# A change to a kernel

A Trainium2 kernel in raw Bass. Each change is traced through the code before it is run; then its result is given, and at the end why.

## The inputs

From the reference program:

~~~python
D_MODEL = 1024
BATCH = 1
SEQ = 512
DEPTH = 2
N_A_LAYERS = DEPTH // 2
N_B_LAYERS = DEPTH - N_A_LAYERS
GDN_HEADS = 8
GDN_DK = 128
GDN_DV = 128
GDN_QK_WIDTH = GDN_HEADS * GDN_DK
GDN_V_WIDTH = GDN_HEADS * GDN_DV
GDN_CONV = 4
GDN_CHUNK = 64
GDN_IN_WIDTH = 2 * GDN_QK_WIDTH + 2 * GDN_V_WIDTH + 2 * GDN_HEADS
FOX_HEADS = 16
FOX_HD = 64
FOX_WIDTH = FOX_HEADS * FOX_HD
FOX_QBLOCK = 128
KV_WIDTH = 2 * FOX_WIDTH + FOX_HEADS
D_FF = int(math.ceil(8 * D_MODEL / 3 / 256) * 256)
RMS_EPS = 1e-6
DEPTH_2 = 1
CHUNK = 64
ROPE_THETA = 10000.0
NEG_INF = -1e30
A_HEADS = 8
A_HEAD_DIM = 64
A_WIDTH = A_HEADS * A_HEAD_DIM
IDX_HEADS = 8
IDX_DIM = 64
IDX_ROPE_DIM = 32
TOPK_MAX = 256
SPARSE_Q_BLOCK = 32
B_HEADS = 8
B_NOPE_DIM = 64
B_ROPE_DIM = 32
B_QK_DIM = B_NOPE_DIM + B_ROPE_DIM
B_V_DIM = 64
B_WIDTH = B_HEADS * B_V_DIM
Q_LORA = 384
KV_LORA = 256
DENSE_Q_BLOCK = 128
D_MIX = A_WIDTH + B_WIDTH
_drawn_inputs = setup_inputs
def setup_inputs(seed=0):
    out = dict(first_inputs(seed))
    for name, value in second_inputs(seed + 1).items():
        if name != "x":
            out[name + "_2"] = value
    return out
def setup_inputs(seed=0):
    import zlib
    import numpy as np
    out = dict(_drawn_inputs(seed))
    spreads = {}
    factors = {'norm_gain_2': 8.0,
     'a_q_norm_2': 8.0,
     'a_k_norm_2': 8.0,
     'b_q_latent_norm_2': 8.0,
     'b_kv_latent_norm_2': 8.0,
     'w_uq_2': 2.952,
     'b_q_norm_2': 8.0,
     'b_k_norm_2': 8.0}
    for name, (base, spread) in spreads.items():
        noise = np.random.default_rng([zlib.crc32(name.encode()), seed]).standard_normal(out[name].shape)
        drawn = base * np.exp(spread * noise) if base else spread * noise
        out[name] = __import__('jax').numpy.asarray(drawn.astype(out[name].dtype))
    for name, factor in factors.items():
        out[name] = (out[name] * factor).astype(out[name].dtype)
    return out
~~~

## The kernel

This version passes the check below. Parts that the changes do not touch are left out, as marked.

~~~python
import math
from contextlib import ExitStack
import numpy as np
import concourse.bass as bass
from concourse import mybir
F32 = mybir.dt.float32
F32R = mybir.dt.float32r
ALU = mybir.AluOpType
ACT = mybir.ActivationFunctionType
AX_X = mybir.AxisListType.X
P = 128
D = 1024
SEQ = 512
# ... lines 14 to 17 left out
FH, FD = 16, 64
# ... lines 19 to 54 left out
AT_GAIN = 112 * KB
AT_XN = 120 * KB
AT_JUNK = 128 * KB
AT_ARENA = 132 * KB
def program(nc, x_in, wpack, wba, wf, gains, convw, vecs, consts, masks, out):
    ctx = ExitStack()
    with ctx:
# ... lines 62 to 65 left out
        def sem(name):
            if name not in sems:
                sems[name] = ctx.enter_context(nc.semaphore(name))
            return sems[name]
# ... lines 70 to 125 left out
        class Norm:
            def __init__(self, turn, nth, nth_stat, g, x_ready, same=None, bank=lambda t: 2 * t):
                self.x0, self.s0, self.p0 = TT * nth, TT * nth_stat, 2 * TT * turn
                self.g, self.x_ready, self.same = g, x_ready, same
                self.ss, self.rt, self.r = (stat(TT) for _ in range(3)) if same is None else (None, None, same.r)
                self.T = Turn(turn, lambda t, k: xn[t % 2][:, k * P:(k + 1) * P],
                              lambda eng, t: eng.wait_ge(sem("norm_xn"), self.x0 + t + 1), bank)
# ... lines 133 to 167 left out
            def dve(self):
                for t in range(0, TT, 2):
                    self.dve_xn(t)
                    self.dve_xn(t + 1)
                    self.T.dve(t)
                    self.T.dve(t + 1)
# ... lines 174 to 178 left out
            def pe_head(self, n, row=None):
                t, T = nc.tensor, self.T
                T.tile_done(t, 1)
                feat_tile(n, 0, piece=True)
                feat_tile(n + 1, 0, halves=(0,), piece=True)
                T.pe_tile(2)
                T.pe_tile(3)
                feat_tile(n + 1, 0, halves=(1,))
# ... lines 187 to 189 left out
        class Turn:
            def __init__(self, nth, src, ready, bank=lambda t: 2 * t, order=(0, 1, 2, 3)):
                self.n0, self.src, self.ready, self.bank, self.order = 2 * TT * nth, src, ready, bank, order
            def pe_tile(self, t, before=None):
                self.ready(nc.tensor, t)
                if before:
                    before(nc.tensor, t)
# ... lines 197 to 201 left out
            def pe(self):
                for t in self.order:
                    self.pe_tile(t)
# ... lines 205 to 213 left out
            def dve(self, t):
                for half in range(2):
                    nc.vector.wait_ge(sem("turn_hi"), self.n0 + 2 * self.order.index(t) + half + 1)
                    o = (slice(None), slice(4 * half, 4 * half + 4), slice(t * P, (t + 1) * P))
                    nc.vector.tensor_tensor(hT_lo[o], PS[:, self.bank(t) + half, :].rearrange("p (k c) -> p k c", k=4),
                                            hT_hi[o].bitcast(F32), ALU.subtract).then_inc(sem("turn_lo"), 1)
# ... lines 220 to 229 left out
        class Mix:
            def __init__(self, nth, stage, nslots, g, x_in=None):
                self.x_in = x_in
                self.n0, self.m0 = TT * nth, (TT - 1) * nth
                self.b, self.ns, self.g = BASE[stage], nslots, g
                self.ss, self.rt, self.r = (stat(TT) for _ in range(3))
# ... lines 236 to 240 left out
            def pe_slot(self, n, first, final, lhi, llo, ready=None, tiles=range(TT), piece=False, halves=False, used=None):
                q = n % 2
                if halves:
                    self.pe_halves(n, lhi, llo, tiles[0])
                    return
                for t in tiles:
                    if ready:
                        ready(t)
                    for kk in range(2):
                        a, b = first and kk == 0, final and kk == 1
                        if piece:
# ... lines 252 to 255 left out
                        for half in range(2):
                            if piece and half:
# ... lines 258 to 265 left out
                    if t == tiles[-1] and (TT - 1 in tiles if used is None else used):
# ... lines 267 to 276 left out
            def pe_last(self, slot, turn=None):
                for m, t in ((0, 0), (0, 1), (1, 0), (1, 1), (0, 2), (1, 2), (0, 3)):
                    slot(m, [t])
# ... lines 280 to 282 left out
                slot(1, [3])
# ... lines 284 to 351 left out
        def feat_tile(n, t, row=None, halves=range(2), piece=False):
            q, ts = n % 2, slice(t * P, (t + 2) * P)
            for h in halves:
                for k in range(KT):
                    w = (slice(None), slice(k * 256 + h * P, k * 256 + (h + 1) * P))
                    o = PS[:, 2 * q + h, ts]
                    if piece and h == 0 and k % 2 == 0:
# ... lines 359 to 366 left out
        def tok_slot(n, k0, nk, cols, bank0, first, final, hi=None, lo=None, tiles=range(TT), piece=False, done=None, turned=0):
            hi, lo = hi or hT_hi, lo or hT_lo
            q = n % 2
            for t in tiles:
                for kk in range(nk):
                    w = (slice(None), slice(kk * cols, (kk + 1) * cols))
                    ts = slice(t * P, (t + 1) * P)
                    o = PS[:, bank0 + (t + turned) % 4, 0:cols]
                    if piece and t == 0:
# ... lines 376 to 378 left out
                    last = nc.tensor.matmul(o, lo[:, k0 + kk, ts], hi_of_slot(n)[w], start=False,
                                            stop=(final and kk == nk - 1))
            if tiles[-1] == TT - 1:
# ... lines 382 to 928 left out
        def gout_slot(m, tiles):
            if m < 2 or tiles[0]:
                low_ready(nc.tensor, BASE["gout"] + m)
            GOUT.pe_slot(BASE["gout"] + m, m == 0, m == 3, lambda kk, tt: hT_hi[:, 2 * m + kk, tt * P:(tt + 1) * P],
                         lambda kk, tt: hT_lo[:, 2 * m + kk, tt * P:(tt + 1) * P],
                         (lambda tt: GT.tile_done(nc.tensor, tt)) if m == 0 else None, tiles, m >= 2 and tiles[0] == 0)
        def pe_gdn():
# ... lines 936 to 1047 left out
            GOUT.pe_last(lambda m, tiles: gout_slot(2 + m, tiles), NF0.T)
# ... lines 1049 to 1214 left out
        class Ffn:
            def __init__(self, l, norm, mix, after):
                self.norm, self.mix, self.next = norm, mix, after
                self.b, self.c = BASE[f"fin{l}"], BASE[f"fout{l}"]
                self.p0, self.h0 = FT * l, NP * l
            def pe(self):
                t = nc.tensor
                self.norm.pe_head(self.b)
                def step(i):
                    for p in range(2):
                        low_ready(t, self.b + p, i)
                        t.wait_ge(sem("ffn_prod"), self.p0 + 2 * i + p - 1)
                        feat_slot((self.b + p) % 2)
                for p in range(2):
                    t.wait_ge(sem("ffn_prod"), self.p0 + p + 1)
                    feat_slot((self.b + p) % 2, self.b + 2 + p)
                with t.Fori(2, NP) as i:
                    step(i)
                def out(m, static, i=0, tiles=range(TT), piece=False):
                    if not piece:
                        low_ready(t, self.c + static, i)
                    t.wait_ge(sem("ffn_lo"), self.h0 + static + 1 + 2 * i)
                    q = static % 2
                    self.mix.pe_slot(self.c + static, m == 0, m == NP - 1,
                                     lambda kk, tt: ahi[q][:, kk, tt * P:(tt + 1) * P],
                                     lambda kk, tt: alo[q][:, kk, tt * P:(tt + 1) * P], free if m == 0 else None,
                                     tiles, piece)
                def free(tt):
                    if tt == 0:
                        t.wait_ge(sem("ffn_prod"), self.p0 + FT)
                out(0, 0, tiles=(2, 3, 0, 1))
                out(1, 1)
                with t.Fori(1, (NP - 3) // 2) as i:
                    out(-1, 0, i)
                    out(-1, 1, i)
                out(-1, NP - 3)
                self.mix.pe_last(lambda m, tiles: out(NP - 2 + m, NP - 2 + m, 0, tiles, m == 1 and tiles[0] == 0),
                                 self.next.T)
# ... lines 1253 to 1285 left out
            def dve(self):
                v = nc.vector
                def step(i):
                    for p in range(2):
                        v.wait_ge(sem("ffn_silu"), self.p0 + 2 * i + p + 1)
                        v.tensor_tensor(act_sb[:, bass.ds(2 * i + p, 1), :].rearrange("p a b -> p (a b)"), sil[p][:, :],
                                        PS[:, 2 * ((self.b + p) % 2) + 1, :], ALU.mult).then_inc(sem("ffn_prod"), 1)
                def low(static, i=0):
                    v.wait_ge(sem("ffn_hi"), self.h0 + static + 1 + 2 * i)
                    v.tensor_tensor(alo[static % 2][:, :, :], act_sb[:, bass.ds(2 * static + 4 * i, 2), :],
                                    ahi[static % 2][:, :, :].bitcast(F32), ALU.subtract).then_inc(sem("ffn_lo"), 1)
                with v.Fori(0, 5) as i:
                    step(i)
                v.wait_ge(sem("ffn_prod"), self.p0 + 4)
                low(0)
                low(1)
                with v.Fori(5, NP) as i:
                    step(i)
                v.wait_ge(sem("ffn_prod"), self.p0 + FT)
                with v.Fori(1, (NP - 1) // 2) as i:
                    low(0, i)
                    low(1, i)
                low(NP - 1)
                dve_chain(self.mix, self.next)
# ... lines 1310 to 1317 stand in the diff
                self.u0 = [2 * sum(len(x) for x in macros[:m]) for m in range(self.n + 1)]
                self.by = {e: [sum(e in c for c in copies[:m]) for m in range(self.n + 1)] for e in "av"}
                self.slabs = 1 + max(x[3] for x in macros[-1])
                self.begins = [min(m for m in range(self.n) if g in self.slabs_of(m)) for g in range(self.slabs)]
                self.ends = [max(m for m in range(self.n) if g in self.slabs_of(m)) for g in range(self.slabs)]
                self.nm, self.rs, self.ri = stat(8), stat(8 * self.slabs), stat(8 * self.slabs)
                self.z, self.end = {}, {}
                for names, count in ((("score", "max", "exp"), self.u0[-1]), (("turned",), 2 * self.n), (("pv",), self.n),
                                     (("pt_a",), self.by["a"][-1]), (("pt_v",), self.by["v"][-1]),
                                     (("ri", "rows", "sums", "spread", "final", "hi", "lo"), self.slabs)):
                    for x in names:
                        self.z[x] = before.end[x] if before else 0
                        self.end[x] = self.z[x] + count
            def slabs_of(self, m):
                return sorted({x[3] for x in self.macros[m]})
            def buffer(self, m):
                return self.p[m % 2]
            def ended(self, m):
                return [g for g in range(self.slabs) if self.ends[g] == m]
            def units(self, m):
                n = len(self.macros[m])
                return [(self.u0[m] + r * n + k, r, k) for r in range(2) for k in range(n)]
            def score(self, m, r, k):
                _, i, c, _, _ = self.macros[m][k]
                return PS[:, self.banks[m % 2][r], c:c + (i + 1) * P]
            def sums_bank(self, g):
                m = self.ends[g] + self.lag
                return PS[:, self.banks[m % 2][0] if m < self.n else self.turned[0], :]
            def pe_scores(self, m):
                t = nc.tensor
                if m >= 2:
                    t.wait_ge(sem("at_exp"), self.z["exp"] + self.u0[m - 1])
                    for g in self.ended(m - 2 - self.lag):
                        t.wait_ge(sem("at_spread"), self.z["spread"] + g + 1)
# ... lines 1352 to 1357 left out
            def pe_turn(self, m):
# ... lines 1359 to 1361 left out
                for r in range(2):
                    t.wait_ge(sem("at_exp"), self.z["exp"] + self.u0[m] + (r + 1) * len(self.macros[m]))
                    for j in range(TT):
                        last = t.transpose(PS[:, self.turned[r], j * P:(j + 1) * P], self.buffer(m)[:, r, j * P:(j + 1) * P], ident)
# ... lines 1366 to 1372 left out
            def pe_values(self, m):
# ... lines 1374 to 1378 left out
                for x, i, c, g, o in self.macros[m]:
                    for j in range(i + 1):
                        for r in range(2):
                            last = t.matmul(PS[64 * r:64 * r + 64, self.outs[g % 2], o * P:(o + 1) * P], self.value(x, r, j),
                                            self.pt[m % 2][:, r, c + j * P:c + (j + 1) * P], start=(j == 0), stop=(j == i))
                last.then_inc(sem("at_pv"), 1)
            def pe(self, begun, hooks):
                for m in range(self.n + 2):
                    if begun <= m < self.n:
                        self.pe_scores(m)
                    if m in hooks:
                        hooks[m]()
                    if 0 <= m - 1 < self.n:
                        self.pe_turn(m - 1)
                    for g in self.ended(m - 1 - self.lag):
                        if m <= self.n:
                            self.pe_sums(g)
                    if 0 <= m - 2 < self.n:
                        self.pe_values(m - 2)
                self.pe_sums(self.slabs - 1)
            def exp(self, m):
                a = nc.scalar
                for n, r, k in self.units(m):
                    _, i, c, g, o = self.macros[m][k]
                    a.wait_ge(sem("at_max"), self.z["max"] + self.u0[m] + (r + 1) * len(self.macros[m]))
                    if m >= 2:
                        a.wait_ge(sem("at_turned"), self.z["turned"] + 2 * (m - 2) + r + 1)
# ... lines 1406 to 1408 left out
            def copy_ready(self, eng, m, r):
                eng.wait_ge(sem("at_turned"), self.z["turned"] + 2 * m + r + 1)
                if m >= 2:
                    eng.wait_ge(sem("at_pv"), self.z["pv"] + m - 1)
            def act_copy(self, m):
                a = nc.scalar
                if self.copies[m] == "a":
                    self.copy_ready(a, m, 1)
                    a.activation(self.pt[m % 2][:, :, :], PS[:, self.turned[0]:self.turned[0] + 2, :], ACT.Copy).then_inc(sem("at_pt_a"), 1)
                if self.copies[m] == "av":
                    self.copy_ready(a, m, 0)
                    a.activation(self.pt[m % 2][:, 0, :], PS[:, self.turned[0], :], ACT.Copy).then_inc(sem("at_pt_a"), 1)
            def dve_copy(self, m):
                v = nc.vector
                if self.copies[m] == "v":
                    self.copy_ready(v, m, 1)
                    v.tensor_copy(self.pt[m % 2][:, :, :], PS[:, self.turned[0]:self.turned[0] + 2, :]).then_inc(sem("at_pt_v"), 1)
                if self.copies[m] == "av":
                    self.copy_ready(v, m, 1)
                    v.tensor_copy(self.pt[m % 2][:, 1, :], PS[:, self.turned[1], :]).then_inc(sem("at_pt_v"), 1)
            def act_high(self, g):
                a = nc.scalar
                a.wait_ge(sem("at_final"), self.z["final"] + g + 1)
                a.activation(hT_hi[:, self.feature(g), :], self.result[g % 2][:, :], ACT.Copy).then_inc(sem("at_hi"), 1)
            def act(self, begun):
                for m in range(self.n + 3 + self.lag):
# ... lines 1435 to 1438 left out
                    for g in self.ended(m - 3 - self.lag):
                        self.act_high(g)
            def dve_max(self, m):
                v = nc.vector
                for n, r, k in self.units(m):
                    x, i, _, _, _ = self.macros[m][k]
                    v.wait_ge(sem("at_score"), self.z["score"] + self.u0[m] + 2 * len(self.macros[m]) - 1 + r)
# ... lines 1446 to 1452 left out
            def dve_spread(self, g):
                v = nc.vector
                v.wait_ge(sem("at_sums"), self.z["sums"] + g + 1)
                if g:
                    v.wait_ge(sem("at_final"), self.z["final"] + g)
                v.tensor_copy(self.factor[:, :], self.sums_bank(g)).then_inc(sem("at_spread"), 1)
            def dve_final(self, g):
                v = nc.vector
                v.wait_ge(sem("at_spread"), self.z["spread"] + g + 1)
                v.wait_ge(sem("at_pv"), self.z["pv"] + self.ends[g] + 1)
                if g >= 2:
                    v.wait_ge(sem("at_lo"), self.z["lo"] + g - 1)
                v.tensor_tensor(self.result[g % 2][:, :], PS[:, self.outs[g % 2], :], self.factor[:, :], ALU.mult).then_inc(sem("at_final"), 1)
            def dve(self, begun, hooks={}):
                for m in range(self.n + 2 + self.lag):
                    if begun <= m < self.n:
                        self.dve_max(m)
# ... lines 1470 to 1482 stand in the diff
                        hooks[m]()
            def pool(self):
                for g in range(self.slabs):
                    self.pool_rows(g)
                    if g:
                        self.pool_low(g - 1)
                self.pool_low(self.slabs - 1)
            def pool_low(self, g):
                e = nc.gpsimd
                e.wait_ge(sem("at_hi"), self.z["hi"] + g + 1)
                x = self.feature(g)
                e.tensor_tensor(hT_lo[:, x, :], self.result[g % 2][:, :], hT_hi[:, x, :].bitcast(F32), ALU.subtract).then_inc(sem("at_lo"), 1)
        FP = FH // 2
        K2 = at("K2", AT_ARENA, [P, FP, SEQ])
        Q2 = at("Q2", AT_ARENA + 16 * KB, [P, FP, SEQ])
        fp = [at(f"fp{i}", AT_ARENA + 32 * KB + 4 * KB * i, [P, 2, SEQ]) for i in range(2)]
        fo_t = [at(f"fo_t{i}", AT_ARENA + 40 * KB + 2 * KB * i, [P, SEQ]) for i in range(2)]
# ... lines 1500 to 1502 left out
        fri = at("fri", AT_ARENA + 50 * KB, [P, SEQ])
        FV = at("FV", AT_ARENA + 64 * KB, [P, TT, D])
        fpt = [at(f"fpt{i}", AT_XN + 4 * KB * i, [P, 2, SEQ]) for i in range(2)]
# ... lines 1506 to 1514 left out
        class First(Couples):
            def pe_products(self, m):
                t = nc.tensor
                for k, (x, i, _, _, _) in enumerate(self.macros[m]):
                    for r in range(2):
                        h = slice(64 * r, 64 * r + 64)
                        t.matmul(self.score(m, r, k), Q2[h, x, i * P:(i + 1) * P], K2[h, x, 0:(i + 1) * P], start=True, stop=False)
                    for r in range(2):
                        h = slice(64 * r, 64 * r + 64)
                        t.matmul(self.score(m, r, k), sel[h, 2 * x + r:2 * x + r + 1].to_broadcast([64, P]), c2[h, 0:(i + 1) * P],
                                 start=False, stop=True).then_inc(sem("at_score"), 1)
            def value(self, x, r, j):
                return FV[:, j, (2 * x + r) * FD:(2 * x + r + 1) * FD]
            def mask(self, x, i):
                return mask_row(0, i)
            def row_tile(self, g, o):
                return frs[:, o, :, :].rearrange("p r d -> p (r d)")
            def feature(self, g):
                return g
            def pool_rows(self, g):
                e = nc.gpsimd
                e.wait_ge(sem("at_ri"), g + 1)
                if g:
                    e.wait_ge(sem("at_sums"), g)
                e.tensor_copy(frs.rearrange("p i r d -> p (i r) d"), bt(self.ri[:, 8 * g:8 * g + 8], [P, 8, FD])).then_inc(sem("at_rows"), 1)
        def couple_macros():
            macros = []
            for x in range(0, FP, 2):
# ... lines 1543 to 1550 stand in the diff
            for m in range(2, 4):
                nc.tensor.wait_ge(sem("heads_a"), h0 + m - 1)
                nc.tensor.wait_ge(sem("heads_v"), h0 + m - 1)
                feat_slot((b + m) % 2, b + m, start if m == 3 else None)
        def act_heads(stage, dst, scale, ms=range(4)):
            b = BASE[stage]
            for m in ms:
                nc.scalar.wait_ge(w_used, b + m + 1)
                nc.scalar.activation(dst[:, 2 * m, :], PS[:, 2 * ((b + m) % 2), :], ACT.Copy,
                                     scale=scale).then_inc(sem("heads_a"), 1)
                act_split(b + m + 2)
        def dve_heads(stage, dst, scale, ms=range(4)):
            b = BASE[stage]
            for m in ms:
                nc.vector.wait_ge(w_used, b + m + 1)
                nc.vector.tensor_scalar(dst[:, 2 * m + 1, :], PS[:, 2 * ((b + m) % 2) + 1, :],
                                        scale, None, ALU.mult).then_inc(sem("heads_v"), 1)
        def pe_fox_scores():
# ... lines 1569 to 1572 left out
            for m in range(2):
                FIRST.pe_scores(m)
        def pe_foxproj():
# ... lines 1576 to 1579 left out
            for m in range(2):
                tok_slot(b + m, 4 * m, 4, 512, 4, m == 0, m == 1, piece=True)
            t.wait_ge(sem("heads_a"), 4)
            t.wait_ge(sem("heads_v"), 4)
            tok_slot(b + 2, 0, 4, 512, 0, True, False, piece=True, turned=2)
            t.wait_ge(sem("fv"), 1)
            small_product(1, 4, "f_logits")
            tok_slot(b + 3, 4, 4, 512, 0, False, True, tiles=[0], piece=True, turned=2)
            turn_logits(6, 2)
            tok_slot(b + 3, 4, 4, 512, 0, False, True, tiles=[1], done="fv_half", turned=2)
# ... lines 1590 to 1592 left out
            tok_slot(b + 3, 4, 4, 512, 0, False, True, tiles=[2, 3], turned=2)
# ... lines 1594 to 1596 left out
            feat_tile(n, 0, piece=True)
# ... lines 1598 to 1603 left out
            feat_tile(n + 1, 0, halves=(0,), piece=True)
# ... lines 1605 to 1607 left out
            feat_tile(n + 1, 0, halves=(1,))
# ... lines 1609 to 1612 left out
        def act_foxproj():
# ... lines 1614 to 1643 left out
            for m in range(2):
                FIRST.exp(m)
            act_heads("fq", Q2, FD ** -0.5, range(3, 4))
        def dve_foxproj():
# ... lines 1648 to 1668 left out
            v.tensor_tensor(lf[:, :, :], fm[:, :, :], fln[:, :, :], ALU.subtract).then_inc(sem("lf"), 1)
            v.wait_ge(sem("c_high"), 1)
            v.scalar_tensor_tensor(out=c2[32:32 + FH, :], in0=PS[0:FH, 5, :], scalar=-1.0, in1=c2[0:FH, :].bitcast(F32),
                                   op0=ALU.mult, op1=ALU.subtract).then_inc(sem("c_low"), 1)
            for t in (2, 3):
                NQ.T.dve(t)
            dve_heads("fq", Q2, FD ** -0.5, range(3))
            for m in range(2):
                FIRST.dve_max(m)
            dve_heads("fq", Q2, FD ** -0.5, range(3, 4))
        def pe_fox():
            t = nc.tensor
            def last_heads():
                t.wait_ge(sem("heads_a"), 8)
                t.wait_ge(sem("heads_v"), 8)
            def slot(m, tiles, used=None):
                if m < 3 or tiles[0]:
                    low_ready(t, BASE["fo"] + m)
                FO.pe_slot(BASE["fo"] + m, m == 0, m == 3, lambda kk, tt: hT_hi[:, 2 * m + kk, tt * P:(tt + 1) * P],
                           lambda kk, tt: hT_lo[:, 2 * m + kk, tt * P:(tt + 1) * P],
                           lambda tt: t.wait_ge(sem("at_lo"), 2 * m + 2), tiles, m == 3 and tiles[0] == 0, used=used)
            def first_tile(tt, m):
                t.wait_ge(sem("at_exp"), FIRST.u0[m + 1])
                t.wait_ge(sem("at_spread"), FP - 1)
                slot(0, [tt], False)
            n = FIRST.n
            FIRST.pe(2, {2: last_heads, n: lambda: first_tile(1, n - 2), n + 1: lambda: first_tile(3, n - 1)})
            slot(1, [1], False)
            t.wait_ge(sem("at_spread"), FP)
            slot(0, [2], False)
            t.wait_ge(sem("at_final"), FP)
            slot(0, [0], True)
            slot(1, [3, 2, 0], True)
            FO.pe_last(lambda m, tiles: slot(2 + m, tiles), NF1.T)
        def act_rows(mix, stage, norm):
            for m in range(2):
                act_split(BASE[stage] + m + 2)
            act_split(BASE[stage] + 4)
            act_chain(mix, norm, BASE[stage] + 5)
        SLOTS_2 = [n for n, _ in SECOND]
        DENSE = ["cq", "qi", "uq0", "uq1", "qa", "ckv", "ka", "ukv0", "ukv1", "ga", "gb", "va"]
        COLS = {n: c1 - c0 for n, (c0, c1) in zip(["qi", "cq", "ckv", "qa", "ka", "va", "ga", "gb"], IN2_BLOCKS)}
        SLOT_OF = {n: BASE["in2"] + SLOTS_2.index(n) for n in SLOTS_2}
        TURNS = ["Tcq", "Tki", "Tqi", "Tckv", "Tqb0", "Tqb1", "Tqa", "Tka", "Tkb0", "Tkb1"]
        ROOTS = ["cq", "qb", "ckv", "qa", "ka", "kb"]
        SUMS = ["qb0", "qb1", "qa", "ka", "kb"]
        qa, ka, qi, va = (at(n, AT_ARENA + 8 * KB * i, [P, TT, AH, AD]) for i, n in enumerate(("qa", "ka", "qi", "va")))
# ... lines 1716 to 1731 left out
        apt = [at(f"apt{i}", AT_ARENA + 16 * KB + 4 * KB * i, [P, 2, SEQ]) for i in range(2)]
        gated = [at(f"gated{i}", AT_GAIN + 6 * KB + 2 * KB * i, [P, SEQ]) for i in range(2)]
        gates = at("gates", AT_GAIN + 10 * KB, [P, SEQ])
# ... lines 1735 to 1749 left out
        def dense(name, after=None):
# ... lines 1751 to 1757 left out
            for m in range(1 if name[0] == "u" else 2):
                for tt in range(TT):
                    if m == 0 and tt % 2 == 0 and s:
                        evac_done(t, DENSE[s - 1], tt // 2)
                    end = "pair" if tt == 1 and (m or name[0] == "u") else None
                    if name in ("uq0", "uq1"):
                        tok_slot(SLOT_OF[name], 0, 3, 384, 0, True, True, lat_hi, lat_lo, [tt], done=end)
                    elif name in ("ukv0", "ukv1"):
                        up_values(int(name[3]), tt, end)
                    else:
                        tok_slot(SLOT_OF[name] + m, 4 * m, 4, COLS[name], 0, m == 0, m == 1, tiles=[tt], piece=True, done=end)
                    if (m, tt) in after:
                        after[m, tt]()
        def up_values(half, tt, end):
            t, q = nc.tensor, SLOT_OF["ukv"] % 2
            for kk in range(2):
                w = (slice(None), slice(kk * D + 512 * half, kk * D + 512 * half + 512))
                ts = slice(tt * P, (tt + 1) * P)
                o = PS[:, tt, :]
# ... lines 1777 to 1781 left out
            elif tt == TT - 1:
# ... lines 1783 to 1844 left out
        def act_turned(name):
            a = nc.scalar
            a.wait_ge(sem("turned"), TURNS.index(name) + 1)
# ... lines 1848 to 1864 left out
        def pe_turned(name):
# ... lines 1866 to 1876 left out
            if name in ("Tcq", "Tckv"):
                src, first, nk = (cqb, 72, 3) if name == "Tcq" else (ckvb, 0, 2)
                for k in range(nk):
                    for tt in range(TT):
                        last = t.transpose(PS[:, 4 + k, tt * P:(tt + 1) * P], src[:, tt, first + k * P:first + (k + 1) * P], ident)
            elif name == "Tki":
                for tt in range(TT):
                    last = t.transpose(PS[:, 7, tt * P:(tt + 1) * P], kir[:, tt, :], ident)
            elif name in ("Tqi", "Tqa", "Tka"):
                src = {"Tqi": qi, "Tqa": qa, "Tka": ka}[name].rearrange("p t h c -> p t (h c)")
                for tt in range(TT):
                    for k in range(4):
                        last = t.transpose(PS[:, 4 + tt, k * P:(k + 1) * P], src[:, tt, k * P:(k + 1) * P], ident)
            else:
                src, q = {"q": qb, "k": kb}[name[1]], int(name[3])
                for tt in range(TT):
                    for j in range(4):
                        last = t.transpose(PS[0:BQ, 4 + tt, j * P:(j + 1) * P], src[:, tt, 4 * q + j, 0:BQ], ident)
            last.then_inc(sem("turned"), 1)
# ... lines 1896 to 2049 left out
        class Last(Couples):
            def pe_products(self, m):
                t = nc.tensor
                for k, (x, i, c, _, _) in enumerate(self.macros[m]):
                    for r in range(2):
                        o = self.score(m, r, k).rearrange("p (j c) -> p j c", c=P)
                        if x < 4:
                            last = t.matmul(o, qb[0:BQ, i, 2 * x + r, :], kb[0:BQ, 0:i + 1, 2 * x + r, :], start=True, stop=True)
                        else:
                            h, f = slice(64 * r, 64 * r + 64), slice((x - 4) * P, (x - 3) * P)
                            last = t.matmul(o, qaT[h, i, f], kaT[h, 0:i + 1, f], start=True, stop=True)
                        last.then_inc(sem("at_score"), 1)
            def buffer(self, m):
                return self.p[2 * (m // 10) + m % 2]
            def value(self, x, r, j):
                return vb[:, j, 2 * x + r, :] if x < 4 else va[:, j, 2 * (x - 4) + r, :]
            def mask(self, x, i):
                return mask_row(1, i) if x < 4 or i == 0 else topm[i - 1][:, 0:(i + 1) * P]
            def dve_max(self, m):
                if m == self.begins[4]:
                    nc.vector.wait_ge(sem("mask"), 3)
                Couples.dve_max(self, m)
            def gate(self, g):
                c = (g + 4) % 8 * P
                return slice(c, c + P)
            def row_tile(self, g, o):
                return gz[:, o, self.gate(g)]
            def feature(self, g):
                return (g + 4) % 8
            def pool_rows(self, g):
                e = nc.gpsimd
                e.wait_ge(sem("at_ri"), self.z["ri"] + g + 1)
# ... lines 2082 to 2088 stand in the diff
            for m in range(2):
                LAST.pe_scores(m)
        def pe_second():
            n = SLOT_OF["cq"]
            N2.T.tile_done(nc.tensor, 1)
            def unit(m, c):
                if m == 0 and c > 1:
                    N2.T.tile_done(nc.tensor, c)
                tok_slot(n + m, 4 * m, 4, COLS["cq"], 0, m == 0, m == 1, tiles=[c], piece=True,
                         done="pair" if c == 1 and m else None)
            for m, c in ((0, 0), (0, 1), (1, 0)):
                unit(m, c)
            N2.T.pe_tile(2)
            N2.T.pe_tile(3)
            for m, c in ((1, 1), (0, 2), (0, 3), (1, 2), (1, 3)):
                unit(m, c)
            def turns(*names):
                return lambda: [pe_turned(x) for x in names]
            def index(k):
                return lambda: pe_index(range(4 * k, 4 * k + 4))
            dense("qi", {(0, 2): turns("Tcq"), (1, 0): turns("Tki")})
            dense("uq0")
            dense("uq1", {(0, 1): turns("Tqi")})
            dense("qa", {(k // 4, k % 4): index(k) for k in range(6)})
            dense("ckv")
            dense("ka", {(0, 2): turns("Tckv"), (1, 0): turns("Tqb0"), (1, 2): turns("Tqb1")})
            dense("ukv0")
            dense("ukv1")
            dense("ga", {(0, 1): turns("Tqa"), (0, 3): turns("Tka"), (1, 2): turns("Tkb0")})
            dense("gb", {(0, 1): turns("Tkb1")})
            dense("va", {(1, 2): pe_scores_early})
            pe_last()
        def pe_last():
# ... lines 2122 to 2132 stand in the diff
                slot(0, [tt], False)
# ... lines 2134 to 2146 stand in the diff
        def act_second():
            B = BASE["in2"]
            act_evac("cq", 0)
            act_lat_squares("cq", 0)
            act_split(B + 2)
            act_evac("cq", 1)
            act_lat_squares("cq", 1)
            root_of("cq")
            act_split(B + 3)
            act_turned("Tcq")
            act_split(B + 4)
            act_turned("Tki")
            act_split(B + 5)
            act_evac("qi", 0)
            act_evac("qi", 1)
            act_evac("uq0", 0)
            act_evac("uq0", 1)
            act_split(B + 6)
# ... lines 2165 to 2218 left out
            for m in range(2):
                LAST.exp(m)
            act_evac("va", 1)
            act_split(BASE["out2"] + 1)
            LAST.act(2)
            for n in range(2):
                act_split(BASE["out2"] + 2 + n)
        def dve_second():
            v = nc.vector
            rounds = iter(range(3 * ROUNDS))
            def top(n):
                for _ in range(n):
                    r = next(rounds)
                    top_find(r)
                    top_mark(r)
# ... lines 2234 to 2236 left out
            dve_lat_low("cq")
            evac_done(v, "qi", 1)
            dve_rope(qi[:, :, :, :], 16, plain, "p_qi")
            dve_sums("qb0")
            dve_mask(1, "negchunk")
            dve_index(range(0, 4))
            dve_sums("qb1")
            dve_index(range(4, 24))
            dve_finish("qb")
            dve_latent("ckv")
            dve_rope_key()
            dve_lat_low("ckv")
            dve_sums("qa")
            dve_finish("qa")
            top(3)
            dve_sums("ka")
            dve_finish("ka")
# ... lines 2254 to 2260 stand in the diff
                v.tensor_tensor(x2, x2, PS[:, 2 * t:2 * t + 2, :], ALU.add).then_inc(sem("out_x"), 1)
            for half in range(2):
                if half:
                    OUT.mix_ready(v, TT - 1)
                else:
                    v.wait_ge(sem("out_half"), 1)
                x2 = x_sb[:, TT - 1, 512 * half:512 * half + 512]
                v.tensor_tensor(x2, x2, PS[:, 2 * TT - 2 + half, :], ALU.add).then_inc(sem("out_x"), 1)
        def sp_second(load):
            s = nc.sync
            for m in range(4):
                n = BASE["out2"] + m
                s.wait_ge(w_lo, 4 * (n - 1))
                s.dma_start(wraw[n % 2][:, :], wpack[BASE["out2"] + (m + 2) % 4]).then_inc(w_loaded[n % 2], 16)
            for t in range(TT - 1):
                s.wait_ge(sem("out_x"), t + 1)
                s.dma_start(out[0, t * P:(t + 1) * P, :], x_sb[:, t, :]).then_inc(sem("out_done"), 16)
# ... lines 2278 to 2296 left out
        def _(a):
# ... lines 2298 to 2303 left out
            FIRST.act(2)
# ... lines 2305 to 2308 left out
        def _(v):
# ... lines 2310 to 2316 left out
            FIRST.dve(2)
# ... lines 2318 to 2320 left out
        def pool_low(n0, n1):
            p = nc.gpsimd
            def low(n, q, width=SLOT, third=False):
                hi, lo = (third_hi, third_lo) if third else (whi[q], wlo[q])
                p.wait_ge(w_hi, n + 1)
                cut = [width * k // 8 * 2 for k in range(5)]
                for a, b in zip(cut, cut[1:]):
                    p.tensor_tensor(lo[:, a:b], wraw[q][:, a:b], hi[:, a:b].bitcast(F32),
# ... lines 2329 to 2346 left out
        def _(p):
# ... lines 2348 to 2371 left out
            FIRST.pool()
# ... lines 2373 to 2376 left out
            LAST.pool()
# ... lines 2378 to 2470 left out
def pack(inputs):
# ... lines 2472 to 2478 left out
    def tiles(w, k0, nk, c0, c1):
        return w[k0 * P:(k0 + nk) * P, c0:c1].reshape(nk, P, c1 - c0).transpose(1, 0, 2)
    def by_features(w, c0, c1):
        for c in range(c0, c1, 256):
            add(tiles(w, 0, KT, c, c + 256))
    def by_tokens(w, blocks, nk=4):
        for c0, c1 in blocks:
            for k0 in range(0, KT, nk):
                add(tiles(w, k0, nk, c0, c1))
    def by_rows(w):
        for k0 in range(0, w.shape[0] // P, 2):
            add(tiles(w, k0, 2, 0, D))
# ... lines 2491 to 2494 left out
    for l in range(2):
# ... lines 2496 to 2501 left out
        for j in range(FT):
            g, u = tiles(w, 0, KT, j * P, (j + 1) * P), tiles(w, 0, KT, DFF + j * P, DFF + (j + 1) * P)
# ... lines 2504 to 2506 left out
    for h in range(2):
        add(tiles(n["w_uq_2"][0], 0, QL // P, 384 * h, 384 * (h + 1)))
    add(tiles(n["w_ukv_2"][0], 0, KVL // P, 0, D))
    by_tokens(n["w_in_2"][0], IN2_BLOCKS[4:])
    by_rows(n["w_out_2"][0])
    small = [tiles(w, 0, KT, c, c + 16).reshape(P, -1) for w, c in ((gin, 4096), (kv, 2 * D))]
# ... lines 2513 to 2533 left out
~~~

## The check

Each version is built for the chip and then run in the instruction-level simulator with its race detector on. The run must end, and the outputs must be finite and agree with the reference within bounds. A version can fail by a data race, a semaphore race, a deadlock, NaN or inf, wrong values, a read of memory that it has not written, or a refusal by the build. The simulator fills memory that was never written with NaN and refuses most reads of bytes that still belong to an earlier tile.

## Change 1, to the kernel above

~~~diff
--- before.py
+++ after.py
@@ -1310,8 +1310,8 @@
         F0 = Ffn(0, NF0, FOUT0, NKV)
         F1 = Ffn(1, NF1, FOUT1, N2)
         class Couples:
-            def __init__(self, before, macros, copies, lag, banks, turned, outs, p, pt, result, factor):
-                self.macros, self.copies, self.lag = macros, copies, lag
+            def __init__(self, before, macros, copies, lag, banks, turned, outs, p, pt, result, factor, ahead=False):
+                self.macros, self.copies, self.lag, self.ahead = macros, copies, lag, ahead
                 self.banks, self.turned, self.outs = banks, turned, outs
                 self.p, self.pt, self.result, self.factor = p, pt, result, factor
                 self.n = len(macros)
@@ -1470,13 +1470,18 @@
                     for g in self.ended(m - 1):
                         if m == self.n:
                             self.dve_inverse(g)
+                    spread = self.ended(m - 1 - self.lag)
+                    if self.ahead and m < self.n:
+                        for g in spread:
+                            self.dve_spread(g)
                     if 0 <= m - 1 < self.n:
                         self.dve_copy(m - 1)
                     for g in self.ended(m - 1):
                         if m < self.n:
                             self.dve_inverse(g)
-                    for g in self.ended(m - 1 - self.lag):
-                        self.dve_spread(g)
+                    if not self.ahead or m >= self.n:
+                        for g in spread:
+                            self.dve_spread(g)
                     for g in self.ended(m - 2 - self.lag):
                         self.dve_final(g)
                     if m in hooks:
@@ -1543,8 +1548,7 @@
                 macros += [[(x, 0, 0, x, 0), (x, 2, P, x, 2)], [(x, 3, 0, x, 3)], [(x, 1, 0, x, 1), (x + 1, 1, 2 * P, x + 1, 1)],
                            [(x + 1, 0, 0, x + 1, 0), (x + 1, 2, P, x + 1, 2)], [(x + 1, 3, 0, x + 1, 3)]]
             return macros
-        FIRST = First(None, couple_macros(), ["v", "av", "v", "a", "av"] + 3 * ["a", "av", "v", "a", "av"], 1, ((2, 3), (6, 7)), (4, 5),
-                      (0, 1), fp, fpt, fo_t, fri)
+        FIRST = First(None, couple_macros(), 20 * ["v"], 2, ((2, 3), (6, 7)), (4, 5), (0, 1), fp, fpt, fo_t, fri, ahead=True)
         def pe_heads(stage, start=None):
             b = BASE[stage]
             h0 = 4 if stage == "fq" else 0
@@ -2082,7 +2086,8 @@
                 y = gz[:, :, self.gate(g)].rearrange("p i (r d) -> p i r d", r=2)
                 f = bt(self.ri[:, 8 * g:8 * g + 8].rearrange("p (i r) -> p i r", r=2), [P, TT, 2, 64])
                 e.tensor_tensor(y, y, f, ALU.mult).then_inc(sem("at_rows"), 1)
-        LAST = Last(FIRST, couple_macros(), 2 * ["a", "av", "a", "a", "av"] + 2 * ["a", "av", "v", "a", "av"], 2, ((4, 5), (6, 7)), (0, 1), (2, 3), ap, apt, gated, gates)
+        LAST = Last(FIRST, couple_macros(), ["v", "v", "av", "av", "v", "a", "v", "av", "av"] + 11 * ["v"], 2,
+                    ((4, 5), (6, 7)), (0, 1), (2, 3), ap, apt, gated, gates, ahead=True)
         OUT = Mix(4, "out2", 4, None)
         def pe_scores_early():
             turned_out(nc.tensor, "Tkb1")
@@ -2122,11 +2127,12 @@
             t = nc.tensor
             def slot(m, tiles, used=None, halves=False):
                 n = BASE["out2"] + m
-                if m < 3 or tiles[0]:
+                piece = m > 1 and tiles[0] == 0
+                if not piece:
                     low_ready(t, n)
                 OUT.pe_slot(n, m == 0, m == 3, lambda kk, tt: hT_hi[:, (2 * m + kk + 4) % 8, tt * P:(tt + 1) * P],
                             lambda kk, tt: hT_lo[:, (2 * m + kk + 4) % 8, tt * P:(tt + 1) * P],
-                            lambda tt: t.wait_ge(sem("at_lo"), LAST.z["lo"] + (4 if m < 2 else 8)), tiles, m == 3 and tiles[0] == 0, halves, used)
+                            lambda tt: t.wait_ge(sem("at_lo"), LAST.z["lo"] + (4 if m < 2 else 8)), tiles, piece, halves, used)
             def first_tile(tt, m, spread):
                 t.wait_ge(sem("at_exp"), LAST.z["exp"] + LAST.u0[m + 1])
                 t.wait_ge(sem("at_spread"), LAST.z["spread"] + spread)
@@ -2134,13 +2140,12 @@
             n = LAST.n
             LAST.pe(2, {1: lambda: evac_done(t, "va", 0), 2: lambda: evac_done(t, "va", 1),
                         n: lambda: first_tile(2, n - 2, LAST.slabs - 2), n + 1: lambda: first_tile(3, n - 1, LAST.slabs - 1)})
-            slot(1, [2, 3], False)
+            slot(1, [2], False)
             t.wait_ge(sem("at_spread"), LAST.z["spread"] + LAST.slabs)
             slot(0, [0], False)
-            slot(1, [0], False)
             t.wait_ge(sem("at_final"), LAST.z["final"] + LAST.slabs)
             slot(0, [1], True)
-            slot(1, [1], True)
+            slot(1, [3, 0, 1], True)
             for m, tt in ((2, 0), (2, 1), (3, 0), (3, 1), (2, 2), (3, 2), (2, 3)):
                 slot(m, [tt])
             slot(3, [3], None, True)
@@ -2254,7 +2259,7 @@
             dve_sums("kb")
             dve_finish("kb")
             top(2 * ROUNDS + 5)
-            LAST.dve(0, {m: lambda: top(1) for m in range(8)})
+            LAST.dve(0, {m: lambda: top(1) for m in (0, 1, 2, 3, 4, 6, 8, 9)})
             for t in range(TT - 1):
                 OUT.mix_ready(v, t)
                 x2 = x_sb[:, t, :].rearrange("p (a b) -> p a b", a=2)
~~~

### Trace

1. Diff hunks, in order.
 - `Couples.__init__`: adds `ahead=False`, stored on the object.
 - `Couples.dve`: with `ahead` and m < n, `dve_spread` moves before `dve_copy(m - 1)`; otherwise it stays after the inverse.
 - `FIRST`: copies become 20 * ["v"], lag goes from 1 to 2, ahead=True. Touches `at_pt_a`, `at_pt_v`, the bank of each sum, and the iteration of each sum, spread, final and high.
 - `LAST`: new copies list, lag stays 2, ahead=True.
 - `pe_last` slot: `piece` is also true for m == 2, tile 0.
 - `pe_last` tail: slot 1 for tiles 3, 0 and 1 is issued after the `at_final` wait.
 - `dve_second`: the `top(1)` hooks move to m in (0,1,2,3,4,6,8,9).

2. List lengths. `couple_macros` adds five macros for each pair of x. FP = 16 // 2 = 8 gives four pairs, so n = 20. FIRST has 20 entries. LAST has 9 + 11 = 20. Hooks in LAST are still 8 in number (0,1,2,3,4,6,8,9), as `range(8)` was, so the count of `top` rounds is unchanged. `by["a"][-1]` for FIRST is 0 and `end` carries that 0 into LAST's z, consistent with no `at_pt_a` increment from FIRST.

3. Slab ends. Field 3 of a macro is the slab. In block b, slab 2b sits in macros 5b, 5b+1 and 5b+2; slab 2b+1 sits in 5b+2, 5b+3 and 5b+4. `ends` is therefore 2, 4, 7, 9, 12, 14, 17, 19. Slab 6 ends at macro 17 and slab 7 at 19.

4. Does moving the spread before the copy block DVE? First trip with lag 2: m = 5, slab 0. `dve_spread(0)` needs `at_sums` 1. PE at m = 5 runs `pe_scores(5)`, `pe_turn(4)`, then `pe_sums(0)`. The turn of macro 4 needs its exp, which needs `dve_max(4)`, issued a trip earlier on DVE. The inverse of slab 0 is issued in DVE trip m = 3, so the pool rows can be ready. `dve_copy(4)` is not needed by `pe_sums(0)` in the printed loop order; the values that consume it are macro 4's, at m = 6. The middle trip m = 12 (slab 3, ends 9) has the same shape. No cycle comes from the reordering in the printed lines.

5. Is the sum's bank free under lag 2? For slab 0, `sums_bank` gives m = 4, bank banks[0][0] = 2. PE writes it after `pe_turn(4)`, whose `at_exp` waits cover macro 4's scores. The next scores in that bank are macro 6's, and `pe_scores(6)` waits on `for g in self.ended(m - 2 - self.lag)`, ended(2) = slab 0, so `at_spread` 1. Slab 6: 17 + 2 = 19 < 20, banks[1][0] = 6. Slab 7: 21 is not below 20, so `turned[0]` = 4, with its sum issued after the loop. These placements are ordered.

6. Are `factor` and the output banks safe with the later finals? `dve_final(g)` is in DVE trip ends + 4 and `dve_spread(g+1)` in trip ends[g+1] + 3. Slab 0: final at 6, next spread at 7. Slab 1: final at 8, next spread at 10. The wait `at_final >= z + g` is met earlier in program order. Slab 2 begins at macro 5, its values are issued at PE trip 7, and final(0) is in DVE trip 6, so no reverse dependency appears there.

7. Who else counts on FIRST's lag? `pe_fox` is unchanged: `FIRST.pe(2, {2: last_heads, n: lambda: first_tile(1, n - 2), n + 1: ...})`, and `first_tile` begins `t.wait_ge(sem("at_exp"), FIRST.u0[m + 1])` then `t.wait_ge(sem("at_spread"), FP - 1)`, which is 7. Can `at_spread` reach 7 before that hook at trip 20?
 The seventh spread is slab 6's: `dve_spread(6)` starts with `v.wait_ge(sem("at_sums"), self.z["sums"] + g + 1)`, z = 0 because `before` is None, so it waits for `at_sums` 7, meaning `pe_sums(6)`.
 PE issues sums on `for g in self.ended(m - 1 - self.lag)`. With lag 1 slab 6 came at m = 17 + 2 = 19, one trip before the hook. With lag 2 it comes at m = 20.

8. Order inside PE trip 20. `begun <= m < self.n` is false, so no scores. Next `if m in hooks: hooks[m]()` runs `first_tile(1, 18)`. Only afterwards come `pe_turn(19)` and `pe_sums(6)`. PE has issued sums for slabs 0 to 5 (trips 5, 7, 10, 12, 15, 17), so `at_sums` is 6 and `at_spread` can be at most 6. The hook waits for 7 on the same queue that must later issue the seventh sum. The producer sits behind the wait.

9. Could another increment meet it? The printed increment of `at_spread` is only in `dve_spread`, one per slab, and LAST's spreads run after FIRST's on DVE in program order. DVE itself stops: in trip 20 its `dve_copy(19)` waits for `at_turned` 40, which PE's blocked `pe_turn(19)` would give. Nothing breaks the cycle.

10. Does LAST have the same fault? Its hook at n passes `LAST.slabs - 2` = 6, and 7 at n + 1, which fits lag 2 (sums of slab 6 issued in trip 20 before hook 21). So LAST is consistent.

11. Remaining hunk, the `pe_last` slots. Tiles 3, 0, 1 of slot 1 are issued in one call ending at tile 1 with used=True, after slot 0's last tile; every tile of both slots is covered once (slot 0: 2, 3, 0, 1; slot 1: 2, 3, 0, 1). The `piece` branch for m == 2 rests on left-out lines, but the run does not reach it.

12. Weighing: the wait in FIRST's trip-20 hook is unsatisfiable on every schedule, and no earlier fault was found in the printed lines. The forecast is that PE stops at `at_spread >= 7` with `at_spread` at 6, DVE stops behind it, and the run ends as a deadlock.

Verdict before the run: it deadlocks (chance of passing: 3 in 100).

### Result

The version deadlocked.

~~~text
DeadlockException: Deadlock detected!
simulate(): machine quiescent with 19 timeline(s) still parked — deadlock:
  core 0 I-10455: parked on SemWait { wait: SyncWait { sync_type: semaphore, id: 178, ant_name: Some("at_turned"), wait_mode: sem_ge_imm, wait_value: Some(40), wait_reg: None }, receive_overhead_ns: 11 }
  core 0 I-11617: parked on SemWait { wait: SyncWait { sync_type: semaphore, id: 182, ant_name: Some("at_sums"), wait_mode: sem_ge_imm, wait_value: Some(7), wait_reg: None }, receive_overhead_ns: 35 }
  core 0 I-12000: parked on SemWait { wait: SyncWait { sync_type: semaphore, id: 101, ant_name: Some("w_lo"), wait_mode: sem_ge_imm, wait_value: Some(272), wait_reg: None }, receive_overhead_ns: 0 }
[cut]
~~~

## Trying a fix

Steps 7 to 9 found it: `at_turned` 40 is DVE in `dve_copy(19)`. `at_sums` 7 is Pool in `pool_rows(7)`. PE's `at_spread` line is cut. The n hook needs six spreads, covering bank 2's last sum (slab 5); bank 6 at n + 1 needs seven.

~~~diff
--- before.py
+++ after.py
@@ -1692,10 +1692,10 @@
                            lambda kk, tt: hT_lo[:, 2 * m + kk, tt * P:(tt + 1) * P],
                            lambda tt: t.wait_ge(sem("at_lo"), 2 * m + 2), tiles, m == 3 and tiles[0] == 0, used=used)
-            def first_tile(tt, m):
+            def first_tile(tt, m, spread):
                 t.wait_ge(sem("at_exp"), FIRST.u0[m + 1])
-                t.wait_ge(sem("at_spread"), FP - 1)
+                t.wait_ge(sem("at_spread"), spread)
                 slot(0, [tt], False)
             n = FIRST.n
-            FIRST.pe(2, {2: last_heads, n: lambda: first_tile(1, n - 2), n + 1: lambda: first_tile(3, n - 1)})
+            FIRST.pe(2, {2: last_heads, n: lambda: first_tile(1, n - 2, FP - 2), n + 1: lambda: first_tile(3, n - 1, FP - 1)})
             slot(1, [1], False)
             t.wait_ge(sem("at_spread"), FP)
~~~

Six sums precede trip 20, so its hook can pass and PE reaches `pe_turn(19)` and `pe_sums(6)`; the seventh spread then frees trip 21. Bank 2's last sum is slab 5 and bank 6's is slab 6, so both tiles stay ordered. The risk is a fault hidden later: DVE copies into `apt`, the new LAST slot order, or the `piece` branch for m == 2, which rest partly on left-out lines. A pass is the likelier end. Chance of passing: 83 in 100.

The patched version passed the check.

The run confirms the cure within the simulator's check; it was not run on a chip. The new thresholds remove the impossible wait, and no part of the change is given up. That tile 1 uses bank 2 and tile 3 bank 6 was inferred: `Mix`'s output lines are left out. `LAST`'s hooks already pass 6 and 7, so they need no mending. No run tested each hunk alone.

## Why change 1 failed

The deciding rule comes from the code: an instruction queue cannot reach a producer that stands behind an unsatisfiable wait on the same queue. Before the change, lag 1 put slab 6's sum in trip 19, one trip ahead of the hook. The Trainium skill's page "Debugging Trainium Hangs" lists unsatisfiable semaphore waits as a cause of hangs, so a chip would hang too (not run).

The trace in hindsight. The forecast was right, and steps 7 to 9 decided it; they hold. The body of `pe_sums` is left out, so the place of the `at_sums` increment was inferred; the parked wait on that semaphore supports it. Step 11 left the `piece` branch for m == 2 open on left-out lines; the patched version keeps that change and passes, which settles it for the simulator. The patched version also keeps the earlier spread and the bank placement of steps 4 and 5.

To carry over. When a software-pipelined loop's lag changes, recount every semaphore threshold that does not follow the lag, in the loop's hooks and elsewhere. Check that every increment it counts, and whatever that increment needs on any queue, can come without first passing the wait.
